# A change to a kernel

A Trainium2 kernel in raw Bass. Each change is traced through the code before it is run; then its result is given, and at the end why.

## The inputs

From the reference program:

~~~python
D_MODEL = 1024
BATCH = 1
SEQ = 256
DEPTH = 2
N_MIXERS = 2
N_EVEN = (DEPTH + 1) // 2
N_ODD = DEPTH // 2
N_MOD = 6
POOL_WINDOWS = (2, 4, 8, 16)
N_POOL_GROUPS = len(POOL_WINDOWS)
POOL_GROUP_DIM = D_MODEL // N_POOL_GROUPS
N_HEADS = 8
HEAD_DIM = D_MODEL // (2 * N_HEADS)
V_HEAD_DIM = 2 * HEAD_DIM
LAMBDA_VEC_INIT_STD = 0.1
N_BUCKETS = 32
MAX_DISTANCE = 128
Q_BLOCK = 128
D_FF = ((8 * D_MODEL // 3 + 255) // 256) * 256
N_EXPERTS = 8
TOP_K = 2
D_FF_EXPERT = 7 * D_MODEL // 2
EPS = 1e-6
kernel_name = "hybrid_pool_diffattn_moe_trunk"
_drawn_inputs = setup_inputs
def setup_inputs(seed: int = 0) -> dict:
    key = jax.random.key(seed)
    ks = jax.random.split(key, 17)
    f32 = jnp.float32
    D = D_MODEL
    nrm = lambda k, shape, fan_in: jax.random.normal(k, shape, f32) * (fan_in ** -0.5)
    return {
        "x": jax.random.normal(ks[0], (BATCH, SEQ, D), f32),
        "c": jax.random.normal(ks[1], (BATCH, D), f32),
        "w_mod": nrm(ks[2], (DEPTH, D, N_MOD * D), D) * 0.5,
        "b_mod": 0.01 * jax.random.normal(ks[3], (DEPTH, N_MOD * D), f32),
        "norm_g": 1.0 + 0.05 * jax.random.normal(ks[4], (DEPTH, 4, D), f32),
        "pool_w": nrm(ks[5], (N_EVEN, N_POOL_GROUPS, POOL_GROUP_DIM, POOL_GROUP_DIM), POOL_GROUP_DIM),
        "pool_scale": 1.0 + 0.1 * jax.random.normal(ks[6], (N_EVEN, D), f32),
        "w_qkv": nrm(ks[7], (N_ODD, D, 3 * D), D),
        "w_o": nrm(ks[8], (N_ODD, D, D), D),
        "subln_g": 1.0 + 0.05 * jax.random.normal(ks[9], (N_ODD, V_HEAD_DIM), f32),
        "lambda_vecs": LAMBDA_VEC_INIT_STD * jax.random.normal(ks[10], (N_ODD, 4, HEAD_DIM), f32),
        "rel_bias": 0.5 * jax.random.normal(ks[11], (N_BUCKETS, N_HEADS), f32),
        "ffn_w_gu": nrm(ks[12], (N_EVEN, D, 2 * D_FF), D),
        "ffn_w_down": nrm(ks[13], (N_EVEN, D_FF, D), D_FF),
        "w_router": nrm(ks[14], (N_ODD, D, N_EXPERTS), D),
        "moe_w_gu": nrm(ks[15], (N_ODD, N_EXPERTS, D, 2 * D_FF_EXPERT), D),
        "moe_w_down": nrm(ks[16], (N_ODD, N_EXPERTS, D_FF_EXPERT, D), D_FF_EXPERT),
    }
def setup_inputs(seed=0):
    import zlib
    import numpy as np
    out = dict(_drawn_inputs(seed))
    spreads = {}
    factors = {}
    for name, (base, spread) in spreads.items():
        noise = np.random.default_rng([zlib.crc32(name.encode()), seed]).standard_normal(out[name].shape)
        drawn = base * np.exp(spread * noise) if base else spread * noise
        out[name] = __import__('jax').numpy.asarray(drawn.astype(out[name].dtype))
    for name, factor in factors.items():
        out[name] = (out[name] * factor).astype(out[name].dtype)
    return out
~~~

## The kernel

This version passes the check below. Parts that the changes do not touch are left out, as marked.

~~~python
import math
from contextlib import ExitStack
import numpy as np
import concourse.bass as bass
from concourse import mybir
from concourse.alu_op_type import AluOpType as ALU
ACT = mybir.ActivationFunctionType
AX_X = mybir.AxisListType.X
F32 = mybir.dt.float32
F32R = mybir.dt.float32r
BF16 = mybir.dt.bfloat16
I32 = mybir.dt.int32
U32 = mybir.dt.uint32
P = 128
D = 1024
S = 256
T = S // P
KC = D // P
# ... lines 19 to 21 left out
NH = 8
HD = 64
N_BUCKETS = 32
MAX_DISTANCE = 128
FF = 2816
NE = 8
# ... lines 28 to 70 left out
    return sum(len(order) for order in ROW_ORDER[:l]) + ROW_ORDER[l].index(g) + 1
def done_rank(l, g):
# ... lines 73 to 84 stand in the diff
        for s in range(S):
            lo = max(0, s - w + 1)
# ... lines 87 to 90 left out
    n = S - 1 - np.arange(S)
    exact = N_BUCKETS // 2
    nf = np.maximum(n, 1).astype(np.float32)
    large = exact + (np.log(nf / np.float32(exact)) / np.float32(math.log(MAX_DISTANCE / exact))
                     * np.float32(N_BUCKETS - exact)).astype(np.int32)
    bucket = np.where(n < exact, n, np.minimum(large, N_BUCKETS - 1))
# ... lines 97 to 103 stand in the diff
    bias_dram = nc.dram_tensor("bias_by_distance", (NH, S + P), F32, kind="Internal").ap()
    h_dram = nc.dram_tensor("expert_input", (S, D), F32, kind="Internal").ap()
    acc_dram = [nc.dram_tensor(f"expert_sum{i}", (S + P, D), F32, kind="Internal").ap() for i in range(2)]
    with ExitStack() as ctx:
        def sb(name, shape, dt=F32):
            return ctx.enter_context(nc.sbuf_tensor(name, shape, dt))
        def sem(name):
            return ctx.enter_context(nc.semaphore(name))
# ... lines 112 to 122 left out
        thi = sb("thi", [P, UNIT], F32R)
        tlo = sb("tlo", [P, UNIT], F32R)
# ... lines 125 to 131 stand in the diff
        mask_b = sb("mask_b", [P, T, NE], BF16)
        wr = sb("wr", [P, KC, NE])
# ... lines 134 to 139 left out
        oss = sb("oss", [P, NH, T])
        posm = sb("posm", [P, T, NE])
        gates = sb("gates", [P, T, NE + 1])
        numbers = sb("numbers", [P, 4])
        plan = sb("plan", [P, 4])
        slot_gate = sb("slot_gate", [P, 1])
        from_token = sb("from_token", [P, 1], I32)
        to_token = sb("to_token", [P, 1], I32)
# ... lines 148 to 154 stand in the diff
        glo = tlo[:, 0:D].rearrange("p (k s) -> p k s", k=KC)
        last_hi, last_lo = thi[:, 0:512], tlo[:, 0:512]
        sg = tmp[:, 0:512]
        actf = tmp[:, 512:1024]
        sel = tmp[:, 1024:1280].rearrange("p (t s) -> p t s", t=T)
# ... lines 160 to 166 stand in the diff
        mask = rt[:, 96:112].rearrange("p (t e) -> p t e", t=T)
        w2 = rt[:, 112:120]
        cnt = rt[:, 120:124]
        diff = rt[:, 124:126]
        top_idx = sb("top_idx", [P, T, 8], U32)
# ... lines 172 to 174 left out
        scr = early("scr", [P, 6 * D])
# ... lines 176 to 191 left out
        pool_m = scr[:, 0:4 * 384].rearrange("p (g s) -> p g s", g=4)
        poolw = scr[:, 1536:3584].rearrange("p (g c e) -> p g c e", g=4, c=2)
        onehot = scr[0:N_BUCKETS, 3584:3840]
        relb = scr[0:N_BUCKETS, 3840:3848]
# ... lines 196 to 202 stand in the diff
        hv3 = hv.rearrange("p (k s) -> p k s", k=KC)
        wide_src = tmp[0:1, 0:2 * D]
        qk_t = scr[:, 0:4096].rearrange("p (m s) -> p m s", m=2 * NH)
        vs = scr[:, 4096:6144].rearrange("p (t e) -> p t e", t=T)
        ht32 = scr[:, 0:2048].rearrange("p (k s) -> p k s", k=KC)
        moe_out = scr[:, 2048:4096].rearrange("p (t d) -> p t d", t=T)
        y_e = scr[:, 4096:5120]
        hg = hs[:, 0, :]
        pooled_t = ysb[:, :, :].rearrange("p t (k s) -> p (t k) s", s=S)
        bias_t = ysb[:, :, :].rearrange("p t (k s) -> p (t k) s", s=S)
# ... lines 213 to 216 left out
        def bank(b, n=512):
            return ps[:, b, 0:n]
        VALUE_BANK = (5, 5, 5, 5, 5, 6, 7, 5)
        def turned_bank(b):
            return bank(2 + b % 2)
# ... lines 222 to 228 left out
        more_consts_loaded = sem("more_consts_loaded")
# ... lines 230 to 233 left out
        wr_loaded = sem("wr_loaded")
# ... lines 235 to 248 left out
        col_ready = sem("col_ready")
# ... lines 250 to 273 left out
        ht_ps = sem("ht_ps")
        ht_hi = sem("ht_hi")
        ht_lo = sem("ht_lo")
        ht32_ready = sem("ht32_ready")
        x_done = sem("x_done")
        link_s = sem("vector_link")
        dist_ps = sem("dist_ps")
# ... lines 281 to 288 stand in the diff
        pooled_ready = sem("pooled_ready")
        mix_ps = sem("mix_ps")
# ... lines 291 to 305 left out
        ot_ps = sem("ot_ps")
        ot_hi = sem("ot_hi")
# ... lines 308 to 314 stand in the diff
        top_ready = sem("top_ready")
        e2_ready = sem("e2_ready")
# ... lines 317 to 459 left out
        def _(pool):
# ... lines 461 to 464 left out
            pool.dma_start(consts[:, 0:2, :], consts_in[:, 0:2 * P].rearrange("p (i s) -> p i s", i=2)).then_inc(consts_loaded, 16)
            pool.dma_start(relb, rel_bias).then_inc(small_loaded, 16)
            pool.dma_start(onehot, onehot_in).then_inc(small_loaded, 16)
# ... lines 468 to 471 left out
            pool.memset(bias_row[:, S:S + P], NEG).then_inc(dist_ready, 1)
            pool.memset(minus_half[:, :], -0.5).then_inc(half_ready, 1)
            pool.memset(rows[:, 5, :], 0.0).then_inc(rows_zeroed, 1)
            pool.memset(zeros[:, :], 0.0).then_inc(zeros_ready, 1)
            pool.wait_ge(rows_zeroed, 1)
            pool.dma_start(rows[0:1, 5, :], b_mod[0:1, 5 * D:6 * D]).then_inc(bmod_loaded[1], 16)
            def next_gain(i, before):
                pool.wait_ge(row_done, done_rank(*before))
                pool.dma_start(gain[:, i % 2, :], norm_g[i // 4, i % 4, :].partition_broadcast(P)).then_inc(gain_loaded[i % 2], 16)
            def inverse_roots(i, col):
                for t in range(T):
                    cc = 4 * i + col + t
                    pool.wait_ge(ss_ready, cc + 1)
                    pool.tensor_scalar(ss[:, cc:cc + 1], ss[:, cc:cc + 1], EPS, None, ALU.add).then_inc(ms_ready, 1)
# ... lines 486 to 491 left out
            for ch in range(2):
                pool.tensor_tensor(poolw[:, :, ch, :], poolw[:, :, ch, :], rows[:, 6, :].rearrange("p (g e) -> p g e", g=4),
# ... lines 494 to 500 stand in the diff
            inverse_roots(1, 0)
            pool.memset(rows[:, 0:3, :], 0.0).then_inc(rows_zeroed, 1)
            pool.memset(rows[:, 6, :], 0.0).then_inc(rows_zeroed, 1)
            pool.wait_ge(rows_zeroed, 3)
# ... lines 505 to 507 left out
            pool.memset(rows[:, 3:5, :], 0.0).then_inc(rows_zeroed, 1)
            pool.wait_ge(rows_zeroed, 4)
# ... lines 510 to 523 stand in the diff
                pool.tensor_tensor(o4, o4, minus_half[:, 0:4], ALU.pow).then_inc(orstd_ready, 1)
            pool.wait_ge(o_ps, NH)
            pool.dma_start(gain[:, 0, :], norm_g[1, 2, :].partition_broadcast(P)).then_inc(gain_loaded[0], 16)
# ... lines 527 to 538 left out
            def experts(ps_no):
                j0, b0 = ps_no * NE, ps_no * (NE - 1)
                def gather(e):
                    pool.wait_ge(g_ps, 2 * (j0 + e))
                    pool.wait_ge(index_ready, j0 + e + 1)
                    pool.indirect_dma_start(hg, None, h_dram, bass.IndirectOffsetOnAxis(ap=from_token[:, 0:1], axis=0)).then_inc(gathered, 16)
                def scatter(e):
# ... lines 546 to 549 left out
                    pool.indirect_dma_start(acc_dram[ps_no], bass.IndirectOffsetOnAxis(ap=to_token[:, 0:1], axis=0), y_e, None,
                                            compute_op=ALU.add).then_inc(scattered, 16)
# ... lines 552 to 561 left out
                pool.wait_ge(scattered, 16 * (b0 + NE - 1))
                dst = moe_out
                if ps_no:
                    pool.wait_ge(g_ps, 2 * (j0 + NE))
# ... lines 566 to 573 left out
        def _(act):
# ... lines 575 to 595 left out
            def finish_shift(l, g):
                act.wait_ge(row_ps, row_rank(l, g))
                b = ROW_BANK[l][g]
                act.copy(rows[:, ROW[l][g], :].rearrange("p (h d) -> p h d", h=2), ps[:, b:b + 2, :]).then_inc(shift_done, 1)
# ... lines 600 to 602 left out
            act.copy(cols[:, :, :], ps[:, 6, 0:9 * KC].rearrange("p (i k) -> p i k", k=KC)).then_inc(cols_ready, 1)
            act.wait_ge(dist_ps, 1)
            act.activation(bias_row[:, 0:S], ps[0:NH, 5, 0:S], ACT.Copy, scale=HD ** 0.5).then_inc(dist_ready, 1)
            def copy_wide(i, b, dst):
                act.wait_ge(wide_ps, i + 1)
                act.copy(dst.rearrange("p (h d) -> p h d", h=2), ps[:, b:b + 2, :]).then_inc(wide_ready, 1)
# ... lines 609 to 612 left out
            act.wait_ge(lam_prod, 2)
            act.activation(lam[:, 2:4], lam[:, 0:2], ACT.Exp).then_inc(lam_exp, 1)
            act.preload_act_table(ACT.Silu)
            act.wait_ge(col_ready, 1)
# ... lines 617 to 626 left out
            act.copy(rows[0:1, 3, :].rearrange("p (h d) -> p h d", h=2), ps[0:1, 2:4, :]).then_inc(shift_copied, 1)
# ... lines 628 to 630 left out
            def modulate(b):
                act.wait_ge(ht_ps, b + 1)
                for k in (2 * b, 2 * b + 1):
                    act.activation(hv[:, k * S:k * S + S], ps[:, 4 + b, (k % 2) * S:(k % 2) * S + S], ACT.Identity,
                                   scale=modc[:, 2, k:k + 1], bias=modc[:, 3, k:k + 1]).then_inc(ht_v, 1)
# ... lines 636 to 638 left out
            for b in range(4):
                act.wait_ge(col_ready, 4 + b // 2)
# ... lines 641 to 662 left out
            def modulate_tile(t, b):
                act.wait_ge(ht_ps, 4 + 2 * t + b + 1)
                for k in range(4 * b, 4 * b + 4):
                    act.activation(hv3[:, k, t * P:t * P + P], ps[:, 4 + 2 * t + b, (k % 4) * P:(k % 4) * P + P], ACT.Identity,
                                   scale=modc[:, 0, k:k + 1], bias=modc[:, 1, k:k + 1]).then_inc(ht_v, 1)
# ... lines 668 to 685 left out
            act.wait_ge(col_ready, 7)
            modulate_tile(0, 0)
            square_residual(1)
            act.wait_ge(col_ready, 9)
            modulate_tile(0, 1)
            modulate_tile(1, 0)
# ... lines 692 to 700 stand in the diff
                c = QKV_ORDER[g]
                if c < 4:
                    dst = qk_t[:, 4 * c:4 * c + 4, :].rearrange("p (b m) s -> p b (m s)", b=2)
# ... lines 704 to 714 stand in the diff
                if g < 5:
                    qkv_out(g - 1)
# ... lines 717 to 724 left out
            def exps(h):
                act.wait_ge(sc_max, h + 1)
                a, st = att_s[h % 3], stat[:, h % 4]
                for cc in range(2):
                    for t in range(T):
                        k0, k1 = (0, P) if t == 0 else (P, P + S)
                        act.activation(a[:, cc, k0:k1], a[:, cc, k0:k1], ACT.Exp, scale=HD ** -0.5,
                                       bias=st[:, 0, 2 * cc + t:2 * cc + t + 1],
                                       accum_out=st[:, 1, 2 * cc + t:2 * cc + t + 1]).then_inc(sc_exp, 1)
            def at_copy(h):
                act.wait_ge(at_ps, h + 1)
                act.copy(att_at[h % 2], bank(4, 384)).then_inc(at_ready, 1)
# ... lines 737 to 777 left out
            def turned(t, b):
                act.wait_ge(ht_ps, 4 * 2 + 2 * t + b + 1)
                act.copy(ht32[:, 4 * b:4 * b + 4, t * P:t * P + P],
                         bank(2 * t + b).rearrange("p (k s) -> p k s", k=4)).then_inc(ht32_ready, 1)
            def expert_high(ps_no, m, e=0):
                r, q = R_MOE + ps_no * NE * EXPERT_UNITS + m, Q_MOE + ps_no * NE * EXPERT_UNITS + m
# ... lines 784 to 795 left out
            square_projected(1)
            for b in range(2):
# ... lines 798 to 804 stand in the diff
            act.wait_ge(top_ready, 1)
            act.activation(w2[:, 0:2], diff, ACT.Exp).then_inc(e2_ready, 1)
            act.preload_act_table(ACT.Silu)
            def experts(ps_no):
                q0, j0, n0 = Q_MOE + ps_no * NE * EXPERT_UNITS, ps_no * NE, ps_no * NE * NCE
                b0 = ps_no * (NE - 1)
                def gathered_high(j):
                    for b in range(2):
                        act.wait_ge(g_ps, 2 * j + b + 1)
                        act.activation(thi[:, 512 * b:512 * b + 512], bank(2 + b), ACT.Copy).then_inc(g_hi, 1)
                def act_high(n, dst):
                    act.wait_ge(e_at, n + 1)
                    act.activation(dst, bank(6), ACT.Copy).then_inc(e_ahi, 1)
                def silu(c, used):
                    act.wait_ge(unit_used, used)
                    act.activation(sg, bank(2 * (c % 2)), ACT.Silu).then_inc(e_sg, 1)
                def expert(e, first, last):
                    for c in range(NCE):
# ... lines 823 to 831 left out
                        if c == 3 and last:
                            act.wait_ge(selt_ps, ps_no + 1)
                            act.copy(selg_t, bank(7, S)).then_inc(selt_ready, 1)
# ... lines 835 to 884 left out
        def _(dve):
            links = [0]
            def link(ins):
                links[0] += 1
                ins.then_inc(link_s, 1)
                dve.wait_ge(link_s, links[0])
# ... lines 891 to 896 left out
            def gemv_unit(r, l, g, cols, n, rounds=0, ro=0, no=0):
# ... lines 898 to 901 left out
                dve.scalar_tensor_tensor(row, raw[:, r % RAW, 0:D], cols(0), row, ALU.mult, ALU.add).then_inc(gemv, 1)
                dve.wait_ge(gemv, n + 1 + no)
                dve.scalar_tensor_tensor(row, raw[:, r % RAW, D:2 * D], cols(1), row, ALU.mult, ALU.add).then_inc(unit_done, 1)
# ... lines 905 to 907 left out
            def finish_rows(l, groups):
                for g in groups:
# ... lines 910 to 919 left out
                    if g % 3 == 1:
                        dve.scalar_tensor_tensor(row, src, 1.0, gv, ALU.add, ALU.mult).then_inc(row_done, 1)
# ... lines 922 to 927 left out
            def residual_mixer():
# ... lines 929 to 934 left out
                for t in range(T):
                    rs = inverse_root(0, 2 + t)
                    dve.wait_ge(gated, T)
                    dve.scalar_tensor_tensor(xs[:, t, :], rows[:, t, :], rs, xs[:, t, :], ALU.mult, ALU.add).then_inc(x_done, 1)
# ... lines 939 to 943 left out
            def residual_tile(t, base, y_col):
                dve.wait_ge(rstd_ready, y_col + 1)
                dve.wait_ge(gated, base + t + 1)
                dve.scalar_tensor_tensor(xs[:, t, :], ysb[:, t, :], rstd[:, y_col:y_col + 1], xs[:, t, :],
                                         ALU.mult, ALU.add).then_inc(x_done, 1)
            def head_units(units):
                for r in units:
# ... lines 951 to 953 left out
                    if pair:
                        dve.wait_ge(unit_done, r)
                        dve.scalar_tensor_tensor(row, raw[:, r % RAW, 0:D], silu_c[:, 2 * pair:2 * pair + 1], row,
                                                 ALU.mult, ALU.add).then_inc(gemv, 1)
# ... lines 958 to 960 left out
                    dve.scalar_tensor_tensor(row, raw[:, r % RAW, D:2 * D], silu_c[:, 2 * pair + 1:2 * pair + 2], row,
                                             ALU.mult, ALU.add).then_inc(unit_done, 1)
            def scale_columns(i, n, src):
                dve.wait_ge(col_ps, n)
                dve.scalar_tensor_tensor(modc[:, 4, :], src, 1.0, cols[:, 3 * i + 1, :], ALU.add, ALU.add).then_inc(col_step, 1)
# ... lines 966 to 970 left out
            scale_columns(0, 1, ps[:, 7, 0:KC]).then_inc(col_ready, 1)
            dve.wait_ge(lam_loaded, 16)
            for i in range(2):
                if i:
                    dve.wait_ge(lam_prod, 1)
                dve.tensor_tensor_reduce(lamj, lamv[:, 2 * i, :], lamv[:, 2 * i + 1, :], 1.0, 0.0,
                                         ALU.mult, ALU.add, lam[:, i:i + 1]).then_inc(lam_prod, 1)
            head_units(range(6, 8))
            dve.wait_ge(col_ps, 2)
            dve.tensor_tensor(modc[:, 1, :], ps[:, 4, 0:KC], cols[:, 0, :], ALU.add).then_inc(col_ready, 1)
            dve.wait_ge(col_ready, 2)
            dve.wait_ge(m1_ps, 1)
            for k in range(KC):
                dve.wait_ge(pooled_ready, k + 1)
                g = k // 2
                dve.scalar_tensor_tensor(pooled_t[:, k, :], ps[:, 2 + g // 2, (g % 2) * S:(g % 2) * S + S], modc[:, 1, k:k + 1],
                                         pooled_t[:, k, :], ALU.mult, ALU.add).then_inc(pooled_done, 1)
# ... lines 988 to 995 left out
            dve.scalar_tensor_tensor(row[:, 0:512], unit[:, 0:512], silu_c[:, KC - 2:KC - 1], row[:, 0:512],
                                     ALU.mult, ALU.add).then_inc(gemv, 1)
            dve.wait_ge(gemv, last + 1)
            dve.scalar_tensor_tensor(row[:, 0:512], unit[:, D:D + 512], silu_c[:, KC - 1:KC], row[:, 0:512],
                                     ALU.mult, ALU.add).then_inc(half_sum, 1)
            dve.scalar_tensor_tensor(row[:, 512:D], unit[:, 512:D], silu_c[:, KC - 2:KC - 1], row[:, 512:D],
                                     ALU.mult, ALU.add).then_inc(half_sum, 1)
            dve.wait_ge(half_sum, 2)
            dve.scalar_tensor_tensor(row[:, 512:D], unit[:, D + 512:2 * D], silu_c[:, KC - 1:KC], row[:, 512:D],
                                     ALU.mult, ALU.add).then_inc(unit_done, 1)
            dve.wait_ge(col_ps, 3)
            dve.tensor_tensor(modc[:, 3, :], ps[:, 0, 0:KC], cols[:, 3, :], ALU.add).then_inc(col_ready, 1)
            def scale_half(h):
                a = slice(4 * h, 4 * h + 4)
                dve.wait_ge(col_ps, 4 + h)
                dve.scalar_tensor_tensor(modc[:, 4, a], ps[:, 1 + 2 * h, 0:4], 1.0, cols[:, 4, a], ALU.add, ALU.add).then_inc(col_step, 1)
                dve.wait_ge(col_step, 2 + h)
                dve.tensor_tensor(modc[:, 2, a], modc[:, 4, a], cols[:, 7, a], ALU.mult).then_inc(col_ready, 1)
# ... lines 1014 to 1068 left out
            def attention_columns(h):
                a, b = slice(4 * h, 4 * h + 4), 3 - h
                dve.wait_ge(col_ps, 6 + h)
                dve.scalar_tensor_tensor(modc[:, 0, a], ps[:, b, 0:4], 1.0, cols[:, 8, a], ALU.add, ALU.mult).then_inc(col_ready, 1)
                dve.tensor_copy(modc[:, 1, a], ps[:, b, 4:8]).then_inc(col_ready, 1)
# ... lines 1074 to 1099 left out
            def project_low(u):
# ... lines 1101 to 1105 left out
                for out, a, b in ((o_lo[0][:, 0:D], 0, D), (ahi[:, :], D, D + 512), (alo[:, :], D + 512, UNIT)):
                    ins = dve.tensor_tensor(out, x[:, a:b], y[:, a:b], ALU.subtract)
                ins.then_inc(unit_done, 1)
            project_low(0)
# ... lines 1110 to 1116 stand in the diff
                for cc in range(2):
                    for t in range(T):
                        k0, k1 = (0, P) if t == 0 else (P, P + S)
                        ins = dve.tensor_tensor_reduce(a[:, cc, k0:k1], ps[:, 2 * (h % 2) + cc, k0:k1],
                                                       bias_t[:, h, P:S] if t == 0 else bias_t[:, h, :], 1.0, NEG,
                                                       ALU.add, ALU.max, st[:, 0, 2 * cc + t:2 * cc + t + 1])
                link(ins)
                dve.tensor_scalar(st[:, 0, :], st[:, 0, :], -HD ** -0.5, None, ALU.mult).then_inc(sc_max, 1)
            def combine(h):
                a, st = att_s[h % 3], stat[:, h % 4]
                dve.wait_ge(sc_exp, 4 * h + 4)
                link(dve.reciprocal(st[:, 2, :], st[:, 1, :]))
                link(dve.scalar_tensor_tensor(st[:, 2, 2:4], st[:, 2, 2:4], lam[:, 0:1], st[:, 1, 0:2], ALU.mult, ALU.mult))
                for t, (k0, k1) in enumerate(((0, P), (P, P + S))):
                    ins = dve.scalar_tensor_tensor(a[:, 0, k0:k1], a[:, 1, k0:k1], st[:, 2, 2 + t:3 + t],
                                                   a[:, 0, k0:k1], ALU.mult, ALU.add)
                ins.then_inc(att_ready, 1)
            def head_square(h):
# ... lines 1135 to 1137 left out
                for t in range(T):
                    o = hs[:, t, h * P:h * P + P]
                    dve.tensor_tensor_reduce(junk[:, t, :], o, o, 1.0 / P, 0.0, ALU.mult, ALU.add,
                                             oss[:, h, t:t + 1]).then_inc(oms_ready, 1)
            def head_eps(pair):
                dve.wait_ge(oms_ready, 2 * T * (pair + 1))
                o4 = oss[:, 2 * pair:2 * pair + 2, :].rearrange("p h t -> p (h t)")
                dve.tensor_scalar(o4, o4, EPS, None, ALU.add).then_inc(omse_ready, 1)
            def head_norm(pair):
                dve.wait_ge(orstd_ready, pair + 1)
                for h in (2 * pair, 2 * pair + 1):
                    for t in range(T):
                        o = hs[:, t, h * P:h * P + P]
                        ins = dve.tensor_scalar(o, o, oss[:, h, t:t + 1], None, ALU.mult)
                    ins.then_inc(on_ready, 1)
# ... lines 1153 to 1188 left out
            dve.wait_ge(more_consts_loaded, 16)
            dve.tensor_copy(counting[:, 0, :], before).then_inc(counting_ready, 1)
            dve.tensor_copy(counting[:, 1, :], ones).then_inc(counting_ready, 1)
            dve.wait_ge(wr_loaded, 32)
            dve.tensor_copy(gates[:, :, NE], numbers[:, 0:T])
            def expert_low(ps_no, m, e=0):
                r, q = R_MOE + ps_no * NE * EXPERT_UNITS + m, Q_MOE + ps_no * NE * EXPERT_UNITS + m
# ... lines 1196 to 1200 left out
            for t in range(T):
# ... lines 1202 to 1205 left out
                dve.wait_ge(rstd_ready, X3[t] + 1)
                dve.wait_ge(scaled, t + 1)
# ... lines 1208 to 1233 stand in the diff
                dve.tensor_copy(flag[:, :], cnt[:, 1:2]).then_inc(route_ready, 1)
            def token_gates():
                dve.wait_ge(e2_ready, 1)
                link(dve.tensor_scalar(w2[:, 2:4], w2[:, 0:2], 1.0, None, ALU.add))
                link(dve.reciprocal(w2[:, 4:6], w2[:, 2:4]))
                link(dve.tensor_tensor(w2[:, 6:8], w2[:, 4:6], w2[:, 0:2], ALU.mult))
                for t in range(T):
                    link(dve.tensor_scalar(gates[:, t, 0:NE], oh[0][:, t, :], w2[:, 4 + t:5 + t], None, ALU.mult))
                    dve.scalar_tensor_tensor(gates[:, t, 0:NE], oh[1][:, t, :], w2[:, 6 + t:7 + t], gates[:, t, 0:NE],
                                             ALU.mult, ALU.add).then_inc(gates_ready, 1)
                dve.wait_ge(gates_ready, T)
            def experts(ps_no):
                q0, j0, n0 = Q_MOE + ps_no * NE * EXPERT_UNITS, ps_no * NE, ps_no * NE * NCE
                b0 = ps_no * (NE - 1)
                def select(e):
                    for t in range(T):
                        dve.tensor_scalar(sel[:, t, :], slots, posm[:, t, bass.ds(e, 1)], None, ALU.is_equal).then_inc(sel_ready, 1)
                def select_gated(e):
                    for t in range(T):
                        dve.tensor_scalar(selg[:, t, :], slots, posm[:, t, bass.ds(e, 1)], gates[:, t, bass.ds(e, 1)],
                                          ALU.is_equal, ALU.mult).then_inc(selg_ready, 1)
                def plan_slots(e):
                    j = j0 + e
                    v = ps[:, 7, NE:NE + 1]
                    dve.wait_ge(plan_ps, j + 1)
                    dve.tensor_scalar(from_token[:, :], v, -1.0, 0.0, ALU.add, ALU.max).then_inc(index_ready, 1)
                    dve.tensor_scalar(plan[:, 2:3], v, 0.0, numbers[:, 2:3], ALU.is_equal, ALU.mult).then_inc(planned, 1)
                    dve.tensor_copy(plan[:, 1:2], ps[:, 7, bass.ds(e, 1)]).then_inc(planned, 1)
                    dve.wait_ge(planned, 3 * j + 1)
                    dve.scalar_tensor_tensor(plan[:, 0:1], v, -1.0, plan[:, 2:3], ALU.add, ALU.add).then_inc(planned, 1)
# ... lines 1264 to 1274 left out
                def times_up(c, n, used):
                    dve.wait_ge(e_sg, n + 1)
                    dve.wait_ge(unit_used, used)
                    dve.tensor_tensor(actf, sg, bank(2 * (c % 2) + 1), ALU.mult).then_inc(e_act, 1)
# ... lines 1279 to 1281 left out
                def add_scattered():
                    dve.wait_ge(acc_loaded, 16 * (ps_no + 1))
                    if ps_no:
                        dve.tensor_tensor(moe_out, moe_out, hs[:, :, :], ALU.add).then_inc(acc_added, 1)
                        dve.wait_ge(acc_added, 1)
                    for i, (t, half, b) in enumerate(SCATTER):
                        dve.wait_ge(scat_ps, 4 * ps_no + i + 1)
                        dst = moe_out[:, t, half * 512:half * 512 + 512]
                        dve.tensor_tensor(dst, dst, bank(b), ALU.add).then_inc(scat_done, 1)
# ... lines 1291 to 1364 left out
            for t, a, b in ((0, 0, D), (1, 0, 512), (1, 512, D)):
                rs = inverse_root(3, 2 + t)
                dve.wait_ge(gated, T * 3 + t + 1)
                dve.scalar_tensor_tensor(xs[:, t, a:b], ysb[:, t, a:b], rs, xs[:, t, a:b], ALU.mult, ALU.add).then_inc(out_ready, 1)
        @block.tensor
        def _(pe):
# ... lines 1371 to 1391 left out
            def keep_clock(b, n):
                for i in range(n):
                    pe.matmul(bank(b, P), zeros[:, :], zeros[:, :], start=True, stop=True)
# ... lines 1395 to 1400 left out
            pe.transpose(ps[:, 6, 0:9 * KC], mcol, ident[0:9 * KC, 0:9 * KC]).then_inc(cols_ps, 1)
            pe.wait_ge(small_loaded, 32)
            pe.matmul(ps[0:NH, 5, 0:S], relb, onehot, start=True, stop=True).then_inc(dist_ps, 1)
# ... lines 1404 to 1421 left out
            pe.wait_ge(dist_ready, 2)
            pe.wait_ge(col_ready, 1)
# ... lines 1424 to 1442 left out
            for t in range(T):
                if t == 0:
                    pe.wait_ge(col_ready, 2)
# ... lines 1446 to 1470 left out
            def turn(t):
                pe.wait_ge(h_ready, T + t + 1)
                for b in range(4):
# ... lines 1474 to 1476 left out
                    if t:
                        mm.then_inc(ht_ps, 1)
# ... lines 1479 to 1541 left out
            def down_tile(t, hi_part, lo_part, sl, last):
                for jj in range(2):
                    a = slice(jj * S + t * P, jj * S + t * P + P)
                    for half in range(2):
                        w = slice(jj * D + half * 512, jj * D + half * 512 + 512)
                        mm = three(bank(4 + 2 * t + half), hi_part[:, a], lo_part[:, a], whi[:, sl, w], wlo[:, sl, w],
# ... lines 1548 to 1557 left out
            def half_sums(h):
                for i, g in enumerate((1, 0)):
                    for k in range(4):
                        mm = pe.matmul(ps[:, 3 - h, 4 * i + k:4 * i + k + 1], rows[:, ROW[1][g], (4 * h + k) * P:(4 * h + k) * P + P],
# ... lines 1562 to 1581 stand in the diff
                if g >= 2:
                    pe.wait_ge(qkv_ready, g - 1)
# ... lines 1584 to 1594 left out
            for t in range(T):
                for kh in range(2):
# ... lines 1597 to 1603 left out
                    for kk in range(4):
                        k, w = 4 * kh + kk, slice(kk * 512, kk * 512 + 512)
                        if t == 0 and k == 6:
                            pe.wait_ge(unit_done, R_GROUP[0] + 2)
                        mm = three(bank(4 + t), thi3[:, k, t * P:t * P + P], tlo3[:, k, t * P:t * P + P],
# ... lines 1609 to 1622 stand in the diff
                if kk == 0:
                    pe.wait_ge(unit_done, R_GROUP[5] + kh + 1)
                for t in range(T):
                    mm = three(bank(6 + t), thi3[:, k, t * P:t * P + P], tlo3[:, k, t * P:t * P + P],
# ... lines 1627 to 1629 left out
            def scores(h):
# ... lines 1631 to 1634 left out
                for q0, n in ((0, P), (P, S)):
                    for cc in range(2):
                        rows_c = slice(cc * HD, cc * HD + HD)
                        mm = pe.matmul(ps[:, 2 * (h % 2) + cc, q0:q0 + n], qk_t[rows_c, h, q0:q0 + P], qk_t[rows_c, NH + h, 0:n],
                                       start=True, stop=True)
                mm.then_inc(sc_ps, 1)
            def values(h):
# ... lines 1642 to 1646 left out
                elif h == NH - 1:
# ... lines 1648 to 1682 left out
            for t in range(T):
                if t:
                    pe.wait_ge(shift_done, done_rank(1, 3))
                for u in range(4):
                    half, kh = u % 2, u // 2
                    if t == 0:
                        if u == 1:
                            pe.wait_ge(o_ready, T * NH)
# ... lines 1691 to 1697 left out
                    for kk in range(4):
# ... lines 1699 to 1702 left out
                        mm = three(bank(4 + 2 * t + half), thi3[:, k, t * P:t * P + P], tlo3[:, k, t * P:t * P + P],
# ... lines 1704 to 1708 left out
            def turn_tokens(t):
                pe.wait_ge(h_ready, 3 * T + t + 1)
                for b in range(2):
                    for k in range(4 * b, 4 * b + 4):
                        mm = pe.transpose(ps[:, 2 * t + b, (k % 4) * P:(k % 4) * P + P], hs[:, t, k * P:k * P + P], ident)
                    mm.then_inc(ht_ps, 1)
# ... lines 1715 to 1724 stand in the diff
            turn_tokens(0)
            pe.wait_ge(wr_loaded, 32)
# ... lines 1727 to 1736 stand in the diff
                      start=True, stop=False, skip_group_check=True)
            pe.matmul(ps[:, 5, NE:2 * NE], counting[:, 1, :], mask_b[:, 0, :], start=False, stop=True, skip_group_check=True)
            pe.matmul(ps[:, 5, 2 * NE:3 * NE], counting[:, 1, :], mask_b[:, 0, :], start=False, stop=False, skip_group_check=True)
            pe.matmul(ps[:, 5, 2 * NE:3 * NE], counting[:, 1, :], mask_b[:, 1, :], start=False, stop=True,
                      skip_group_check=True).then_inc(pos_ps, 1)
            keep_clock(0, 8)
            def experts(ps_no):
                r0, j0, n0 = R_MOE + ps_no * NE * EXPERT_UNITS, ps_no * NE, ps_no * NE * NCE
# ... lines 1745 to 1751 left out
                def turn_gathered(e):
                    pe.wait_ge(gathered, 16 * (j0 + e))
                    for b in range(2):
                        for k in range(4 * b, 4 * b + 4):
                            mm = pe.transpose(ps[:, 2 + b, (k % 4) * P:(k % 4) * P + P], hg[:, k * P:k * P + P], ident)
                        mm.then_inc(g_ps, 1)
                def plan_slots(e):
                    pe.wait_ge(sel_ready, T * (e + j0) + T)
                    for t in range(T):
                        mm = pe.matmul(ps[:, 7, 0:NE + 1], sel[:, t, :], gates[:, t, :], start=(t == 0), stop=(t == T - 1))
# ... lines 1762 to 1868 left out
                pe.wait_ge(e_act, n0 + NE * NCE)
# ... lines 1870 to 1874 left out
def kernel(x, c, w_mod, b_mod, norm_g, pool_w, pool_scale, w_qkv, w_o, subln_g, lambda_vecs, rel_bias,
# ... lines 1876 to 1878 left out
    consts, pool_m, onehot = shape_constants()
# ... lines 1880 to 1891 left out
~~~

## The check

Each version is built for the chip and then run in the instruction-level simulator with its race detector on. The run must end, and the outputs must be finite and agree with the reference within bounds. A version can fail by a data race, a semaphore race, a deadlock, NaN or inf, wrong values, a read of memory that it has not written, or a refusal by the build. The simulator fills memory that was never written with NaN and refuses most reads of bytes that still belong to an earlier tile. The race detector takes semaphore waits and drains, with what follows from them, as order. Queue order serves between TensorE's matmuls and transposes, except in the row-tile case below; on another engine it does not order a compute instruction's write after an earlier compute instruction's read, whatever the distance. It also counts as data races, when nothing orders them, two engines on one PSUM bank and 32-partition quadrant, reads included; two matmuls from different row tiles of one tiling mode into one bank and quadrant; and two Pool instructions in which different Q7 cores both read or both write the same 16 partitions, the cores being counted from each operand's start partition. A wait on an engine's compute instruction covers its earlier compute instructions. Most reads of SBUF or PSUM bytes last written under another tensor's name are refused, padding included.

## Change 1, to the kernel above

~~~diff
--- before.py
+++ after.py
@@ -73,12 +73,11 @@
     return sum((b % 3 == 0) == (g % 3 == 0)
                for a in range(l + 1) for b in ROW_ORDER[a] if row_rank(a, b) <= row_rank(l, g))
 def shape_constants():
-    consts = np.zeros((P, 5, P), np.float32)
+    consts = np.zeros((P, 4, P), np.float32)
     consts[:, 0] = np.eye(P)
     consts[:, 1] = 1.0
     consts[:, 2] = np.triu(np.ones((P, P)), 1)
-    consts[:, 3] = np.arange(P)[None, :]
-    consts[:, 4] = np.eye(P)[::-1]
+    consts[:, 3] = np.arange(1, P + 1)[None, :]
     pool = np.zeros((P, len(WINDOWS), S + P), np.float32)
     for g, w in enumerate(WINDOWS):
         full = np.zeros((S, S), np.float64)
@@ -97,7 +96,7 @@
     onehot = np.zeros((N_BUCKETS, S), np.float32)
     onehot[bucket, np.arange(S)] = 1.0
     numbers = np.arange(1, 3 * P + 1, dtype=np.float32).reshape(3, P).T
-    return np.concatenate([consts.reshape(P, 5 * P), numbers], axis=1), pool.reshape(P, -1), onehot
+    return np.concatenate([consts.reshape(P, 4 * P), numbers], axis=1), pool.reshape(P, -1), onehot
 def build_trunk(nc, x, c, w_mod, b_mod, norm_g, pool_w, pool_scale, w_qkv, w_o, subln_g, lambda_vecs,
                 rel_bias, ffn_w_gu, ffn_w_down, w_router, moe_w_gu, moe_w_down,
                 consts_in, pool_in, onehot_in, out):
@@ -125,7 +124,7 @@
         ahi = sb("ahi", [P, 512], F32R)
         alo = sb("alo", [P, 512], F32R)
         tmp = sb("tmp", [P, 2304])
-        consts = sb("consts", [P, 5, P])
+        consts = sb("consts", [P, 4, P])
         subln = sb("subln", [P, 4])
         zeros = sb("zeros", [P, P], BF16)
         counting = sb("counting", [P, 2, P], BF16)
@@ -148,7 +147,7 @@
         flag = sb("flag", [P, 1], I32)
         cols = sb("cols", [P, 9, KC])
         modc = sb("modc", [P, 5, KC])
-        ident, ones, before, slots, reverse = (consts[:, i, :] for i in range(5))
+        ident, ones, before, slots = (consts[:, i, :] for i in range(4))
         thi3 = thi[:, :].rearrange("p (k s) -> p k s", k=KC)
         tlo3 = tlo[:, :].rearrange("p (k s) -> p k s", k=KC)
         ghi = thi[:, 0:D].rearrange("p (k s) -> p k s", k=KC)
@@ -160,7 +159,6 @@
         selg = tmp[:, 1280:1536].rearrange("p (t s) -> p t s", t=T)
         selg_t = tmp[:, 1536:1792]
         rt = tmp[:, 1792:2304]
-        logits = rt[:, 0:16].rearrange("p (t e) -> p t e", t=T)
         top = rt[:, 16:32].rearrange("p (t e) -> p t e", t=T)
         idx_f = rt[:, 48:64].rearrange("p (t e) -> p t e", t=T)
         oh = [rt[:, 64 + 16 * i:80 + 16 * i].rearrange("p (t e) -> p t e", t=T) for i in range(2)]
@@ -196,7 +194,6 @@
         bias_row = scr[0:NH, 3848:3848 + S + P]
         lamv = scr[:, 4352:4608].rearrange("p (v d) -> p v d", v=4)
         lamj = scr[:, 4608:4672]
-        bias_rev = scr[:, 4096:6144].rearrange("p (h k) -> p h k", h=NH)
         mcol = scr[0:9 * KC, 4672:4672 + P]
         gate_bias = scr[0:1, 4800:4800 + D]
         hv = tmp[:, 0:UNIT]
@@ -281,8 +278,6 @@
         dist_ready = sem("dist_ready")
         dist_stored = sem("dist_stored")
         bias_loaded = sem("bias_loaded")
-        bias_ps = sem("bias_ps")
-        bias_ready = sem("bias_ready")
         lam_prod = sem("lam_prod")
         lam_exp = sem("lam_exp")
         pooled_ps = sem("pooled_ps")
@@ -308,7 +303,6 @@
         ot_lo = sem("ot_lo")
         down_ps = sem("down_ps")
         wo_ps = sem("wo_ps")
-        ht32_rest = sem("ht32_rest")
         counting_ready = sem("counting_ready")
         gates_ready = sem("gates_ready")
         lg_ps = sem("lg_ps")
@@ -494,7 +488,7 @@
                                    ALU.mult).then_inc(scale_folded, 1)
             pool.dma_start(subln[:, 0:1], subln_g[0, :].rearrange("(p o) -> p o", o=1)).then_inc(subln_loaded, 16)
             pool.dma_start(wr[:, :, :], w_router[0].rearrange("(k p) e -> p k e", p=P)).then_inc(wr_loaded, 16)
-            pool.dma_start(numbers[:, 0:3], consts_in[:, 5 * P:5 * P + 3]).then_inc(wr_loaded, 16)
+            pool.dma_start(numbers[:, 0:3], consts_in[:, 4 * P:4 * P + 3]).then_inc(wr_loaded, 16)
             pool.wait_ge(dist_ready, 2)
             pool.dma_start(bias_dram, bias_row).then_inc(dist_stored, 16)
             inverse_roots(0, 2)
@@ -510,14 +504,14 @@
             pool.dma_start(rows[0:1, 3:5, :], b_mod[1:2, 4 * D:6 * D].rearrange("a (g d) -> a g d", d=D)).then_inc(bmod_loaded[3], 16)
             pool.wait_ge(ht_lo, 4)
             next_gain(3, (0, 2))
-            pool.dma_start(consts[:, 2:5, :], consts_in[:, 2 * P:5 * P].rearrange("p (i s) -> p i s", i=3)).then_inc(more_consts_loaded, 16)
+            pool.dma_start(consts[:, 2:4, :], consts_in[:, 2 * P:4 * P].rearrange("p (i s) -> p i s", i=2)).then_inc(more_consts_loaded, 16)
             pool.wait_ge(dist_stored, 16)
             pool.wait_ge(lam_prod, 2)
-            pool.dma_start(bias_rev, bass.AP(tensor=bias_dram.tensor, offset=0,
-                                             ap=[(1, P), (S + P, NH), (1, S)])).then_inc(bias_loaded, 16)
             next_gain(5, (0, 5))
             inverse_roots(1, 2)
             inverse_roots(2, 0)
+            pool.dma_start(bias_t, bass.AP(tensor=bias_dram.tensor, offset=P - 1,
+                                           ap=[(-1, P), (S + P, NH), (1, S)])).then_inc(bias_loaded, 16)
             for pair in range(4):
                 pool.wait_ge(omse_ready, pair + 1)
                 o4 = oss[:, 2 * pair:2 * pair + 2, :].rearrange("p h t -> p (h t)")
@@ -692,9 +686,6 @@
             modulate_tile(1, 1)
             act.wait_ge(ss_ready, 4 * 2 + T)
             high(R_GROUP[1], Q_QKV + 2)
-            def copy_bias(b):
-                act.wait_ge(bias_ps, b + 1)
-                act.copy(bias_t[:, 2 * b:2 * b + 2, :], bank(b).rearrange("p (h k) -> p h k", h=2)).then_inc(bias_ready, 1)
             def qkv_out(g):
                 act.wait_ge(unit_used, Q_QKV + 2 * g + 2)
                 src = ps[:, 4 + 2 * (g % 2):6 + 2 * (g % 2), :]
@@ -704,11 +695,8 @@
                 else:
                     dst = vs[:, :, (c - 4) * 512:(c - 3) * 512]
                 act.copy(dst, src).then_inc(qkv_ready, 1)
-            for b in range(3):
-                copy_bias(b)
             high(R_GROUP[1] + 1, Q_QKV + 3)
             qkv_out(0)
-            copy_bias(3)
             for g in range(2, 6):
                 high(R_GROUP[g], Q_QKV + 2 * g)
                 high(R_GROUP[g] + 1, Q_QKV + 2 * g + 1)
@@ -798,7 +786,8 @@
                 turned(0, b)
             square_sum(1)
             expert_high(0, 0)
-            turned(1, 0)
+            for b in range(2):
+                turned(1, b)
             act.preload_act_table(ACT.Exp)
             expert_high(0, 1)
             expert_high(0, 2)
@@ -1110,7 +1099,7 @@
             def row_max(h):
                 dve.wait_ge(sc_ps, h + 1)
                 if h == 0:
-                    dve.wait_ge(bias_ready, 4)
+                    dve.wait_ge(bias_loaded, 16)
                 if h >= 3:
                     dve.wait_ge(at_ps, h - 2)
                 a, st = att_s[h % 3], stat[:, h % 4]
@@ -1208,26 +1197,23 @@
                 dve.scalar_tensor_tensor(hs[:, t, :], hs[:, t, :], rstd[:, X3[t]:X3[t] + 1], rows[:, ROW[1][3], :],
                                          ALU.mult, ALU.add).then_inc(h_ready, 1)
             expert_low(0, 0)
-            dve.wait_ge(ht_ps, 4 * 2 + 4)
-            dve.tensor_copy(ht32[:, 4:8, P:S], bank(3).rearrange("p (k s) -> p k s", k=4)).then_inc(ht32_rest, 1)
             dve.wait_ge(lg_ps, 1)
-            link(dve.tensor_copy(logits, bank(4, 16).rearrange("p (t e) -> p t e", t=T)))
+            logits = bank(4, 16).rearrange("p (t e) -> p t e", t=T)
             for t in range(T):
                 ins = dve.max(top[:, t, :], logits[:, t, :])
             link(ins)
             for t in range(T):
                 ins = dve.max_index(top_idx[:, t, :], top[:, t, :], logits[:, t, :])
             link(ins)
-            link(dve.tensor_copy(idx_f, top_idx[:, :, :]))
+            link(dve.tensor_scalar(idx_f, top_idx[:, :, :], 1.0, None, ALU.add))
             for i in range(2):
-                for t in range(T):
-                    ins = dve.tensor_scalar(oh[i][:, t, :], slots[:, 0:NE], idx_f[:, t, i:i + 1], None, ALU.is_equal)
+                ins = dve.tensor_tensor(oh[i], slots[:, 0:NE].unsqueeze(1).broadcast_to([P, T, NE]),
+                                        idx_f[:, :, i:i + 1].broadcast_to([P, T, NE]), ALU.is_equal)
             link(ins)
             dve.tensor_tensor(mask_b[:, :, :], oh[0], oh[1], ALU.add).then_inc(mask_ready, 1)
             link(dve.tensor_tensor(mask, oh[0], oh[1], ALU.add))
             dve.wait_ge(pos_ps, 1)
             link(dve.scalar_tensor_tensor(posm[:, :, :], bank(5, 16).rearrange("p (t e) -> p t e", t=T), 1.0, mask, ALU.add, ALU.mult))
-            link(dve.tensor_scalar(posm[:, :, :], posm[:, :, :], -1.0, None, ALU.add))
             def overflow():
                 link(dve.tensor_reduce(cnt[:, 0:1], ps[:, 5, 16:24], AX_X, ALU.max))
                 link(dve.tensor_scalar(cnt[:, 1:2], cnt[:, 0:1], float(P), None, ALU.is_gt))
@@ -1562,20 +1548,15 @@
                                        ones[:, 0:1], start=True, stop=True)
                 mm.then_inc(col_ps, 1)
             half_sums(0)
-            def bias(b):
-                pe.matmul(bank(b), reverse, bias_rev[:, 2 * b:2 * b + 2, :].rearrange("p h k -> p (h k)"),
-                          start=True, stop=True).then_inc(bias_ps, 1)
             def turn_normalized(t):
                 pe.wait_ge(h_ready, 2 * T + t + 1)
                 for b in range(2):
                     for k in range(4 * b, 4 * b + 4):
                         mm = pe.transpose(ps[:, 4 + 2 * t + b, (k % 4) * P:(k % 4) * P + P], hs[:, t, k * P:k * P + P], ident)
                     mm.then_inc(ht_ps, 1)
-            pe.wait_ge(bias_loaded, 16)
             pe.wait_ge(more_consts_loaded, 16)
             turn_normalized(0)
             half_sums(1)
-            bias(0)
             pe.wait_ge(col_ready, 7)
             keep_clock(3, 4)
             def qkv_group(g):
@@ -1609,14 +1590,9 @@
                                    whi[:, q % SPL, w], wlo[:, q % SPL, w], k == 0, k == KC - 1, False)
                     if t:
                         mm.then_inc(unit_used, 1)
-            bias(1)
-            pe.wait_ge(col_ready, 9)
-            bias(2)
-            bias(3)
             for g in range(1, 5):
                 qkv_group(g)
             pe.wait_ge(qkv_ready, 4)
-            pe.wait_ge(bias_ready, 4)
             def last_values(k):
                 kh, kk = divmod(k, 4)
                 q, w = Q_QKV + 10 + kh, slice(kk * 512, kk * 512 + 512)
@@ -1715,10 +1691,7 @@
             def router(t):
                 for k in range(KC):
                     if k % 4 == 0:
-                        if t and k:
-                            pe.wait_ge(ht32_rest, 1)
-                        else:
-                            pe.wait_ge(ht32_ready, 2 * t + k // 4 + 1)
+                        pe.wait_ge(ht32_ready, 2 * t + k // 4 + 1)
                     mm = pe.matmul(ps[:, 4, t * NE:t * NE + NE], ht32[:, k, t * P:t * P + P], wr[:, k, :],
                                    start=(k == 0 and t == 0), stop=(k == KC - 1), skip_group_check=True)
                 return mm
@@ -1727,10 +1700,10 @@
             router(0)
             pe.wait_ge(gated, 2 * T + 2)
             row_sum(1, 5)
-            keep_clock(5, 24)
+            keep_clock(5, 8)
             turn_tokens(1)
             router(1).then_inc(lg_ps, 1)
-            keep_clock(0, 12)
+            keep_clock(0, 24)
             pe.wait_ge(counting_ready, 2)
             pe.wait_ge(mask_ready, 1)
             pe.matmul(ps[:, 5, 0:2 * NE], counting[:, 0, :], mask_b[:, :, :].rearrange("p t e -> p (t e)"),
~~~

### Trace

1. Hunks in order.
- `shape_constants`: five constant planes become four; plane 3 changes from 0..127 to 1..128; the reversed identity goes; `numbers` moves to column 4·128 = 512.
- `consts` in SBUF is [P, 4, P]; `reverse`, the SBUF `logits`, `bias_rev`, and semaphores `bias_ps`, `bias_ready`, `ht32_rest` go.
- Pool: loads of `numbers` and planes 2:4 change; the bias load goes straight into `bias_t` (over `ysb`), later in the queue and with partition step -1.
- ACT: the four `copy_bias` calls go; `turned(1, 1)` is added.
- DVE: `row_max(0)` waits on `bias_loaded`; the `ht32` copy goes; `logits` is PSUM bank 4; one-hot and `posm` arithmetic change.
- PE: `bias(b)` on banks 0..3 goes, with waits `bias_loaded`, `col_ready` 9 and `bias_ready` 4; the router waits only on `ht32_ready`; clock-keeping counts on banks 5 and 0 change.

2. Constants. Width is 4·128 + 3 = 515. `consts_in[:, 4 * P:4 * P + 3]` reads columns 512..514, which are `numbers`. The second load fills planes 2 and 3 from columns 256..511. `before` is still plane 2 and `slots` plane 3. DVE waits `more_consts_loaded` 16 before copying `before`, so `slots` is written before its first printed read. The input declaration in `kernel` is left out. SBUF shrinks by 512 bytes per partition.

3. Does the direct load give the same bias? The old load put `dram[h, p + k]` in partition p, and the reversed identity turned that into `dram[h, 127 - p + k]`. The new pattern has offset 127 and steps -1, 384, 1, so partition p, head h, key k reads h·384 + 127 - p + k. Partition 0 covers 127..382; partition 127 covers 0..255. Head 7 ends at 7·384 + 382 = 3070, below 8·384 = 3072. Nothing is out of bounds. For row 128 + p the distance is 255 - (127 - p + k) = 128 + p - k, as needed; indices from 256 hit the `NEG` tail. The destination [P, 8, 256] has dim 0 as partitions and later dims inside one `ysb` row of 2048 floats.

4. Is a negative step legal on this DMA? It is on the DRAM side, where the partition rule does not apply; the last dim is contiguous with step 1; dtypes match, so there is no cast. There are 128·8 = 1024 runs of 1 KiB, as before. The Trainium skill does not say that a DMA's DRAM step must be positive. This remains the one builder-dependent point, and nothing printed makes it fail.

5. Is `ysb` free when the DMA writes it? Its last layer-0 reader shown is `residual_tile`, which reads `ysb[:, t, :]` and increments `x_done`. ACT's `square_residual(1)` follows that, and its `ss_ready` is awaited by Pool: `inverse_roots(2, 0)` has cc = 8 and 9, so it waits for 9 and 10. The body of `square_residual` is left out, but it takes the square sum of the new residual, which needs `x_done`. The DMA is issued after that wait, so those DVE reads and the earlier ACT square of y (columns 6, 8) are ordered before it. Had the DMA stayed at its old place, it would have had no such order; the move supplies it.

6. RAW on DRAM: `pool.wait_ge(dist_stored, 16)` precedes the load on Pool, and 16 means all data landed. The reader waits `bias_loaded` 16, with one DMA on that semaphore. Later heads on DVE come after that wait. Pool reaches the DMA without anything from attention: it needs `ss_ready` 10, which ACT produces before `qkv_out(0)`. No cycle.

7. The removed waits also protected `scr`. `bias_row` is scr columns 3848..4231. Its store DMA reads them, and ACT later writes `qk_t` (0..4095) and `vs` (4096..6143) there. Previously `bias_loaded` carried Pool's `dist_stored` wait to PE and then ACT. Is an order left? Pool waits `dist_stored` before `inverse_roots(1, 2)`; that yields the roots for columns 6 and 7, of which 6 is a y column; DVE's `residual_tile` waits `rstd_ready, y_col + 1`; then `x_done`, the ACT square, and `act.wait_ge(ss_ready, 4 * 2 + T)` before `qkv_out(0)`. The chain reaches ACT. `lamv` was read before `lam_prod` 2, which ACT awaited before its Exp. `mcol` was transposed by PE long before, and `unit_used` covers earlier PE work. `gate_bias` readers are left out.

8. PSUM after removing `bias(b)`. `half_sums(0)` writes bank 3, `half_sums(1)` bank 2. Counting `col_ready`: 1, 2, 3, then 4 and 5 from `scale_half`, then 6, 7 and 8, 9 from `attention_columns`. PE waits 7 before `keep_clock(3, 4)`, so bank 3 has been read. Bank 2 is next written by `scores(1)`. Is it after 9? ACT waits `col_ready` 9 before `modulate_tile(0, 1)`, whose columns k = 4..7 feed PE's QKV products, so every score matmul follows. Banks 0 and 1 are first reused later than before. The deleted `bias_ready` wait guarded ACT reads that no longer exist.

9. Router transposes. `turned(1, 1)` waits `ht_ps` 8 + 2 + 1 + 1 = 12, the old DVE wait, and writes the same k = 4..7, columns 128..255. It raises `ht32_ready` to 4; PE at t = 1, k = 4 waits 2 + 1 + 1 = 4. `turn_tokens(1)` waits for neither copy, so no cycle arises. Gathered transposes later write banks 2 and 3 after PE's wait on 4, so ACT's reads are finished.

10. Logits in PSUM. DVE waits `lg_ps` 1, after the last router matmul. `max` reads one PSUM input; `max_index` takes `top` from SBUF and `logits` from PSUM. That pair is two one-input instructions, and only one tensor is in PSUM; DVE reads of PSUM are allowed. PE meanwhile runs `keep_clock(0, 24)` on bank 0, then waits `mask_ready` 1, which comes after the linked `max_index`. Bank 4 is neither collided with nor overwritten. Bank 0's ACT read ended before `ht32_ready` 1, awaited by router(0). Bank 5 only gets fewer dummy matmuls.

11. One-hots. `idx_f` becomes index + 1, in 1..8, against slots 1..8. Shapes are [P, 2, 8] with zero-step broadcasts, which a source may have. Both inputs start at partition 0. A link follows the second instruction and covers the first, and `idx_f` is linked before them. u32 to fp32 is exact here.

12. Positions. `posm` was (pos + 1)·mask - 1 against slots 0..127; now (pos + 1)·mask against 1..128. A selected token at position 0 gives 1 and matches slot partition or column 0; position 127 gives 128; unselected gives 0 and matches nothing. `select` and `select_gated` both use `slots`. `plan_slots` works from `numbers`, unshifted. Second-pass handling of `posm` is left out; a shift by 128 would commute with the new origin.

13. Weighing. No race, missing increment or value change follows from the printed lines. The riskiest new access is the DMA into `ysb`, closed by `pool.wait_ge(ss_ready, cc + 1)` at cc = 9 and, for its reader, `dve.wait_ge(bias_loaded, 16)`. The residual risk is the build's treatment of the -1 step and the broadcast operands. The forecast is a pass.

Verdict before the run: it passes the check (chance of passing: 80 in 100).

### Result

The version was refused by the build.

~~~text
ValueError: I-1820: neuron-cc cannot compile the DMA traced at kernel.py:513. Its source access pattern on bias_by_distance is [[-1, 128], [384, 8], [1, 256]] ([step, count] in elements, after Bass reshaped it to match the other side), starting at element 127. Dim 0 has a step of -1, and only a later dim may step backwards through DRAM. Issue one DMA for each step of dim 0, or copy in forward order and reorder afterwards (a matmul with a flipped identity reverses the partitions of finite values).
  line 1863, in kernel: result = run_bass_kernel_spmd(nc, [arrays], core_ids=[0])
~~~

## Trying a fix

The message refuses the DMA at kernel.py:513, the load of `bias_t`: its source pattern on `bias_by_distance` is [[-1, 128], [384, 8], [1, 256]] from element 127. Change 1 wrote `ap=[(-1, P), (S + P, NH), (1, S)]` there, so dim 0, the 128 partitions, steps backwards through DRAM. Partition p must still receive h·384 + 127 - p + k. A repair has to supply that order with a forward dim 0. Storing 128 copies of each head's 384-element row does so: with a partition step of 383, element 383·p + 127 + k lies in copy p at 127 - p + k. This repair keeps the direct load, whereas the message's flipped identity would restore the removed matmuls, and one DMA per partition would take 128.

~~~diff
--- before.py
+++ after.py
@@ -101,5 +101,5 @@
                 rel_bias, ffn_w_gu, ffn_w_down, w_router, moe_w_gu, moe_w_down,
                 consts_in, pool_in, onehot_in, out):
-    bias_dram = nc.dram_tensor("bias_by_distance", (NH, S + P), F32, kind="Internal").ap()
+    bias_dram = nc.dram_tensor("bias_by_distance", (NH, P, S + P), F32, kind="Internal").ap()
     h_dram = nc.dram_tensor("expert_input", (S, D), F32, kind="Internal").ap()
     acc_dram = [nc.dram_tensor(f"expert_sum{i}", (S + P, D), F32, kind="Internal").ap() for i in range(2)]
@@ -491,5 +491,5 @@
             pool.dma_start(numbers[:, 0:3], consts_in[:, 4 * P:4 * P + 3]).then_inc(wr_loaded, 16)
             pool.wait_ge(dist_ready, 2)
-            pool.dma_start(bias_dram, bias_row).then_inc(dist_stored, 16)
+            pool.dma_start(bias_dram, bias_row.unsqueeze(1).broadcast_to([NH, P, S + P])).then_inc(dist_stored, 16)
             inverse_roots(0, 2)
             inverse_roots(1, 0)
@@ -512,5 +512,5 @@
             inverse_roots(2, 0)
             pool.dma_start(bias_t, bass.AP(tensor=bias_dram.tensor, offset=P - 1,
-                                           ap=[(-1, P), (S + P, NH), (1, S)])).then_inc(bias_loaded, 16)
+                                           ap=[(S + P - 1, P), (P * (S + P), NH), (1, S)])).then_inc(bias_loaded, 16)
             for pair in range(4):
                 pool.wait_ge(omse_ready, pair + 1)
~~~

All three source steps, 383, 49152 and 1, are now positive. The last element read is 7·49152 + 127·383 + 127 + 255 = 393087, below 8·128·384 = 393216, and every element is written by the store, whose completion Pool still awaits at 16. The new risks are the zero-step middle dim of the SBUF source, which a DMA source may have, a larger internal tensor, and a fault in left-out `posm` handling hidden until now. A pass is likely. Chance of passing: 82 in 100.

The patched version passed the check.

The run confirms that the skewed load builds and that the check passes; the patched version was not run on a chip. The patch cures the fault: no dim of the load steps backwards, and no wait is added. It gives up the small table, since the store now writes 128 copies of each head's row. A copy within DRAM, with the heads as dim 0 and the partition step of -1 in a later dim, is another place to mend, untested.

## Why change 1 failed

The deciding rule comes from the message: dim 0 of this DRAM source may not step backwards, and only a later dim may. Before the change the load used `(1, P)` on the partitions, and the `reverse` matmul reversed them afterwards, so the old load stayed within the rule.

On a chip. The build refuses this version, so no program exists and nothing reaches a chip.

The trace in hindsight. Step 4 went wrong. It asked "Is a negative step legal on this DMA?" and answered "It is on the DRAM side, where the partition rule does not apply". Being free of the SBUF partition rule does not make a backward step legal in dim 0 of the DRAM side. The step then closed with "nothing printed makes it fail", which treats silence as permission. Step 13 named the -1 step as a residual risk and still forecast a pass.

The removed lines were the clue: `consts[:, 4] = np.eye(P)[::-1]`, the `reverse` matmul and the four copies served to flip partitions after a forward load. The address arithmetic in step 3 is right, and the patched version reads the same values.

To carry over. When a change folds a partition reversal into a DMA, check the sign of dim 0 in its DRAM access pattern as well as bounds and order: a backward dim 0 is refused at build. A copy per partition, read with a step one short of the copy's size, gives the same values with a forward dim 0.
